# A change to a kernel

A Trainium2 kernel in raw Bass. Each change is traced through the code before it is run; then its result is given, and at the end why.

## The inputs

From the reference program:

~~~python
D_MODEL = 1024
BATCH = 1
SEQ = 512
DEPTH = 1
CHUNK = 64
Q_BLOCK = 128
CONV_DIM = D_MODEL // 2
CONV_WIDTH = 3
N_HEADS = 8
NOPE_DIM = 64
ROPE_DIM = 32
V_DIM = 64
Q_LORA = 384
KV_LORA = 256
ROPE_THETA = 10000.0
D_FF = 2816
PLE_DIM = 256
EPS = 1e-6
QK_DIM = NOPE_DIM + ROPE_DIM
SPLIT_SIZES = (CONV_DIM, CONV_DIM, CONV_DIM, Q_LORA, KV_LORA, ROPE_DIM, D_MODEL, D_MODEL)
N_IN = CONV_DIM * 3 + Q_LORA + KV_LORA + ROPE_DIM + 2 * D_MODEL
DEPTH_2 = 2
N_MIXERS = 3
EXPAND = 2
D_INNER = EXPAND * D_MODEL
GLA_HEADS = 4
GLA_DK = D_MODEL // GLA_HEADS
GLA_DV = D_INNER // GLA_HEADS
GLA_RANK = 16
GLA_GATE_NORM = 16.0
GLA_CHUNK = 64
DSA_HEADS = 16
DSA_HEAD_DIM = D_INNER // DSA_HEADS
IDX_HEADS = 8
IDX_DIM = 64
TOPK_MAX = 256
ATTN_SCALE = DSA_HEAD_DIM ** -0.5
INDEX_SCALE = (IDX_HEADS ** -0.5) * (IDX_DIM ** -0.5)
CONV_WIDTH_2 = 31
ROPE_THETA_2 = 500000.0
DSA_ROT_DIM = DSA_HEAD_DIM // 4
IDX_ROT_DIM = IDX_DIM // 4
ALPHA = (2 * DEPTH_2) ** 0.25
NORM_EPS = 1e-5
def setup_inputs(seed=0):
    out = dict(first_inputs(seed))
    for name, value in second_inputs(seed + 1).items():
        if name != "x":
            out[name + "_2"] = value
    return out
def setup_inputs(seed=0):
    import zlib
    import numpy as np
    out = dict(_drawn_inputs(seed))
    spreads = {}
    factors = {'g_q_lat': 8.0,
     'g_kv_lat': 7.359,
     'b_ffn_conv': 7.149,
     'gla_b_a_2': 7.194,
     'gla_gn_g_2': 8.0}
    for name, (base, spread) in spreads.items():
        noise = np.random.default_rng([zlib.crc32(name.encode()), seed]).standard_normal(out[name].shape)
        drawn = base * np.exp(spread * noise) if base else spread * noise
        out[name] = __import__('jax').numpy.asarray(drawn.astype(out[name].dtype))
    for name, factor in factors.items():
        out[name] = (out[name] * factor).astype(out[name].dtype)
    return out
~~~

## The kernel

This version passes the check below. Parts that the changes do not touch are left out, as marked.

~~~python
import numpy as np
from contextlib import ExitStack
import concourse.bass as bass
from concourse import mybir
F32 = mybir.dt.float32
F32R = mybir.dt.float32r
I32 = mybir.dt.int32
U32 = mybir.dt.uint32
ACT = mybir.ActivationFunctionType
ALU = mybir.AluOpType
P = 128
T = 512
QT = T // P
D = 1024
KD = D // P
# ... lines 16 to 20 left out
JF = DFF // P
# ... lines 22 to 27 left out
GH, GDK, GDV, GRANK = 4, 256, 512, 16
# ... lines 29 to 33 left out
DSA_SCALE = DHD ** -0.5
INDEX_SCALE = (IH ** -0.5) * (ID ** -0.5)
ALPHA = 4 ** 0.25
# ... lines 37 to 42 stand in the diff
          ("gla_a", 6), ("gla", 16 * GH - 4), ("ln1", 2), ("ple2", KD),
          ("idx", 7), ("dsa", 3 * DH),
          ("ln2", 2), ("ple3", KD)]
U0 = {}
_n = 0
for _name, _count in STAGES:
    U0[_name] = _n
# ... lines 50 to 52 left out
RAW = 4
SLOTS = 2
# ... lines 55 to 62 left out
def attn_unit(name):
    return U0["attn"] + ATTN_UNITS.index(name)
# ... lines 65 to 139 left out
    def __init__(self, sem, names, n=1):
        self.sem, self.names, self.n = sem, names, n
        self.per = len(names)
        self.credit = max(self.per, 1)
        self.total = self.credit + n * self.per
        self.next = 0
    def at(self, name, i=0):
        return i * self.per + (self.credit + self.names.index(name) + 1)
    def done(self, ins, name):
        assert self.names[self.next] == name, (self.names[self.next], name)
        self.next = (self.next + 1) % self.per
        ins.then_inc(self.sem, 1)
# ... lines 152 to 156 left out
def build(nc, ins, out):
    ctx = ExitStack()
    with ctx:
        def sb(name, shape, dt):
            return ctx.enter_context(nc.sbuf_tensor(name, shape, dt))
        def sem(name):
            return ctx.enter_context(nc.semaphore(name))
        raw = sb("raw", [P, RAW, 8 * P], F32)
        w_hi = sb("w_hi", [P, SLOTS, 8, P], F32R)
        w_lo = sb("w_lo", [P, SLOTS, 8, P], F32R)
        op_hi = sb("op_hi", [P, KD, T], F32R)
        op_lo = sb("op_lo", [P, KD, T], F32R)
        h = sb("h", [P, KD, T], F32)[:, :, :]
        area = nc.alloc_sbuf_tensor_at("area", [P, 2 * KD * T], F32R, offset=nc.sbuf_base)
        eb = sb("eb", [P, 2 * KD, T], F32)
# ... lines 172 to 178 stand in the diff
        row_parts = sb("row_parts", [P, 2 * QT], F32R)[:, :]
        row_mask = sb("row_mask", [P, 2 * QT], F32)[:, 0:QT]
        ones_r = nc.alloc_sbuf_tensor_at("ones_r", [P, P], F32R, offset=nc.sbuf_base + 4 * C0["tri"])[:, :]
        cst = sb("cst", [P, CONSTS], F32)
        gain = sb("gain", [P, GAINS], F32)
        st = sb("st", [P, 64], F32)
        ps = [ctx.enter_context(nc.psum_tensor(f"bank{b}", [P, T], F32)) for b in range(8)]
# ... lines 186 to 188 left out
        def gcol(name, i):
            return gain[:, bass.ds(G0[name] + i, 1)]
        ident, ones = const("ident"), const("ones")[:, 0:P]
        rs, acc, sq = fx[:, 0, :], fx[:, 1, :], fx[:, 2, :]
        total_hi, total_lo = total[:, 2 * T:3 * T], total[:, 0:T]
        row_home = {"lat": total[:, T:2 * T], "res1": total[:, 0:T], "ln2": total[:, 0:T]}
        def pair(at, n, x=r2):
# ... lines 196 to 202 left out
        ob_hi, ob_lo = pair(0, 4)
# ... lines 204 to 209 left out
        ya_hi, ya_lo = pair(8, 4)
        mix_hi, mix_lo = pair(16, 8)
        f_hi, f_lo = pair(0, HJ)
        p_hi, p_lo = pair(24, 2)
# ... lines 214 to 219 stand in the diff
        gv_hi, gv_lo = pair(8, 4)
        at_hi, at_lo = pair(16, 3)
        ga_hi, ga_lo = pair(22, 5)
        x2_hi, x2_lo = pair(0, 8)
        def oz_hi(n):
            return op_hi[:, n] if n < KD else x2_hi[:, n - KD]
        def oz_lo(n):
            return op_lo[:, n] if n < KD else x2_lo[:, n - KD]
# ... lines 228 to 292 left out
        landed = [sem(f"landed{r}") for r in range(RAW)]
        hi_ready = sem("hi_ready")
        half_hi, half_ready = sem("half_hi"), sem("half_ready")
        split_ready = sem("split_ready")
        unit_done = sem("unit_done")
# ... lines 298 to 305 left out
        v_in = [sem(f"v_in{k}") for k in range(2)]
        wi_in = sem("wi_in")
        turned_hi = sem("turned_hi")
# ... lines 309 to 314 stand in the diff
            S[name] = {"act": Steps(sem(f"act_{name}"), act, n), "dve": Steps(sem(f"dve_{name}"), dve, n),
                       "pe": Steps(sem(f"pe_{name}"), pe, n)}
        M8 = range(KD)
        stage("start", 1,
              [f"{a}{m}" for m in M8 for a in ("hi", "sq")] + ["sumh", "sqrt", "sin", "abs"],
              [f"{a}{m}" for m in M8 for a in ("lo", "acc") if (a, m) != ("acc", 0)]
              + ["pos", "suml", "ang0", "turn", "whole", "red1", "red2", "red3", "clip", "rs"],
              ["sum"])
        LB = range(5)
        stage("lat", 1,
              [f"sq{b}" for b in LB[:4]] + ["sqrt_q", "sq4", "hi0", "hi1", "sqrt_kv", "hi2", "turned", "hi3", "hi4", "cos"],
              ["z0", "z1", "z2", "acc1", "acc2", "z3", "quarter", "sin0", "mask", "rs_q", "high_q", "low_q", "rows_q", "z4", "n0", "n1", "acc4", "lo1", "n2", "lo0",
# ... lines 327 to 329 left out
        V4 = range(QT)
        stage("attn", 1,
              ["qf_0", "k0h", "k1h", "kh_0", "kh_1", "qh_0"] + [f"vh{t}" for t in V4] + sum([attn_act(p) for p in range(NH // 2)], []),
# ... lines 333 to 341 stand in the diff
              + [x for m in range(0, KD, 2) for x in ([f"hi{m}", f"hi{m + 1}"] if m else []) + [f"{a}{m + n}" for n in range(2) for a in ("k", "sq")]]
              + ["sqrt2", "row2"],
              ["rs"] + [x for m in range(0, KD, 2) for x in [f"{a}{m + n}" for n in range(2) for a in ("sc", "h")]
                        + [f"lo{m}", f"lo{m + 1}"] + [f"w{n}" for n in (m - 2, m - 1) if n > 0]] + [f"w{KD - 2}", f"w{KD - 1}", "rs2", "high2", "low2", "rows2"],
              ["e0", "sum", "e1", "root", "e2", "sum2", "turn2", "row2"])
        for half in (0, 1):
            stage(f"up{half}", HJ, ["g0", "ge", "v0", "hi"],
# ... lines 349 to 435 left out
        def ple_stage(name, t):
            first = ["g0", "g1", "hi0", "g2", "hi1", "t0", "g3", "hi2", "t1", "hi3", "t2", "t3"]
            late = [x for m in range(4, KD) for x in (f"g{m}", f"hi{m}", f"t{m}")]
# ... lines 439 to 452 left out
        for g, (n, first, end, tiles) in enumerate(index_groups()):
# ... lines 454 to 466 left out
            dsa_act += [f"oh_{x}" for x in dsa_late(n - DH + 2)]
        stage("dsa", 1, dsa_act,
              sum([dsa_slot(DSA_DVE, n) + [f"ol_{x}" for x in dsa_late(n - DH + 3)] for n in range(-3, DH)], []),
# ... lines 470 to 476 stand in the diff
        def ln_column(n):
            return st[:, 32 + 4 * n:36 + 4 * n]
        def row_column(bank):
# ... lines 480 to 492 left out
        def enter(eng, who, name, others=("act", "dve", "pe"), after=None):
            k = ORDER.index(name)
            if k:
                before = S[after or ORDER[k - 1]][who]
                eng.wait_ge(before.sem, before.total)
            mine = S[name][who]
            eng.sem_inc(mine.sem, mine.credit)
            for other in others:
                if other != who:
# ... lines 502 to 507 stand in the diff
                sp.dma_start(raw[:, r, :], ins["weights"][bass.ds(u, 1)].rearrange("a p n -> (a p) n")).then_inc(landed[r], 16)
            def load_attn(name, r):
                if name[0] == "c":
                    load_from(U0["attn"] + int(name[1:]) + NH, r)
                    return
                if name[0] == "h":
                    n = int(name[1:])
                    blocks = raw[:, r, 0:5 * P].rearrange("p (k n) -> p k n", n=P)
                    def columns(at, head, first, width, some, done):
                        source = ins["weights"][U0["attn"] + head, :, 0:5 * P].rearrange("p (k n) -> p k n", n=P)
                        sp.dma_start(blocks[:, some, at:at + width], source[:, some, first:first + width]).then_inc(done, 16)
# ... lines 519 to 532 left out
                for b in range(2):
                    o = (3 + int(name[1])) * P + b * VD
                    sp.dma_start(raw[:, r, 0:T].rearrange("p (a b n) -> p b a n", b=2, n=VD)[:, b], heads[:, b, :, o:o + VD]).then_inc(v_in[int(name[1])], 16)
            def load_dsa(u, name, r):
# ... lines 537 to 542 left out
                else:
# ... lines 544 to 546 left out
                    sp.dma_start(raw[:, r, :].rearrange("p (a n) -> p a n", a=2),
                                 ins["weights"][first:first + 2, :, o:o + 4 * P].rearrange("a p n -> p a n")).then_inc(landed[r], 16)
            def load_from(u, r):
                sp.dma_start(raw[:, r, :], ins["weights"][u]).then_inc(landed[r], 16)
            def load_rank(u, r):
                sp.dma_start(raw[0:32, r, :], ins["weights"][u, 0:32]).then_inc(landed[r], 16)
                for g in range(1, QT):
                    sp.dma_start(raw[32 * g:32 * g + 32, r, :], ins["weights"][u, 0:32]).then_inc(rank_in, 16)
            def load_index_keys(r):
                keys, weights = U0["idx"] + 3, U0["idx"] + 6
                blocks = raw[:, r, :].rearrange("p (k n) -> p k n", n=P)
                sp.dma_start(blocks[:, :, ID:ID + IH], ins["weights"][weights].rearrange("p (k n) -> p k n", n=P)[:, :, 0:IH]).then_inc(wi_in, 16)
                sp.wait_ge(wi_in, 16)
                sp.dma_start(blocks[:, :, 0:ID], ins["weights"][keys].rearrange("p (k n) -> p k n", n=P)[:, :, 0:ID]).then_inc(landed[r], 16)
# ... lines 561 to 564 left out
            sp.dma_start(raw[:, 0, 0:4 * P], ins["weights"][0, :, 0:4 * P]).then_inc(first_in, 16)
            sp.dma_start(h[:, 0], ins["x"][0]).then_inc(x_first, 16)
            sp.dma_start(raw[:, 0, 4 * P:8 * P], ins["weights"][0, :, 4 * P:8 * P]).then_inc(landed[0], 16)
# ... lines 568 to 573 left out
            early, late = C0["mla_bias"], C0["inv_freq"]
            sp.dma_start(cst[:, 0:early], ins["consts"][:, 0:early]).then_inc(cst_in, 16)
            sp.dma_start(cst[:, late:], ins["consts"][:, late:]).then_inc(cst_in, 16)
# ... lines 577 to 580 left out
            sp.dma_start(cst[:, early:late], ins["consts"][:, early:late]).then_inc(cst_rest, 16)
# ... lines 582 to 648 left out
            for who in ("act", "dve", "pe"):
                sp.wait_ge(end[who].sem, end[who].total)
            sp.wait_ge(out_sem, 16 * KD)
        @block.gpsimd
        def _(pool):
            values = [attn_unit("V0"), attn_unit("V1")]
            pairs = [attn_unit(f"h{n}") for n in range(0, NH, 2)]
            queries = [attn_unit(f"h{n}") for n in range(1, NH, 4)]
            def missing(u):
                return sum(x % RAW == u % RAW and u > x for x in values)
            halves = [*range(HALVED), *sorted(attn_unit(f"c{n}") for n in range(3 * JC)), U0["gla_a"]]
            def split_half(u, r):
# ... lines 661 to 663 left out
                pool.sem_inc(pool_held, 1)
                def part(at, end, hi_done, ready, count):
                    hi, lo = [w[:, s].rearrange("p k n -> p (k n)")[:, at:end] for w in (w_hi, w_lo)]
                    pool.tensor_scalar(hi, raw[:, r, at:end], 1.0, 0.0, ALU.mult, ALU.add).then_inc(hi_done, 1)
                    pool.wait_ge(hi_done, count)
                    pool.tensor_tensor(lo, raw[:, r, at:end], hi.bitcast(F32), ALU.subtract).then_inc(ready, 1)
# ... lines 670 to 674 left out
            def split(u, r, free, w=8 * P, at=0, done=None):
                s = r % SLOTS
                if free:
                    pool.wait_ge(unit_done, done or u - (SLOTS - 1))
                hi = w_hi[:, s].rearrange("p k n -> p (k n)")[:, at:w]
                lo = w_lo[:, s].rearrange("p k n -> p (k n)")[:, at:w]
                pool.sem_inc(pool_held, 1)
                pool.tensor_scalar(hi, raw[:, r, at:w], 1.0, 0.0, ALU.mult, ALU.add).then_inc(hi_ready, 1)
                pool.wait_ge(hi_ready, u + 1)
                pool.tensor_tensor(lo, raw[:, r, at:w], hi.bitcast(F32), ALU.subtract).then_inc(split_ready, 1)
            def split_turned_keys(u, r):
# ... lines 686 to 689 left out
                hi, both = [w[:, s].rearrange("p k n -> p (k n)") for w in (w_hi, w_lo)]
                pool.sem_inc(pool_held, 1)
                pool.tensor_scalar(hi, raw[:, r, :], 1.0, 0.0, ALU.mult, ALU.add).then_inc(hi_ready, 1)
                pool.tensor_scalar(of(both, 0), of(raw[:, r, :], 0), 1.0, 0.0, ALU.mult, ALU.add).then_inc(turned_hi, 1)
                pool.wait_ge(hi_ready, u + 1)
                pool.tensor_tensor(of(both, 1), of(raw[:, r, :], 0), of(hi.bitcast(F32), 0), ALU.subtract).then_inc(split_ready, 1)
            def split_rank_down(u, r):
                x = raw[:, r, :].rearrange("p (k n) -> p k n", n=P)[:, :, 0:32]
                hi, lo = rank_down[:, :, 0:32], rank_down[:, :, 32:64]
                pool.sem_inc(pool_held, 1)
                pool.tensor_scalar(hi, x, 1.0, 0.0, ALU.mult, ALU.add).then_inc(hi_ready, 1)
                pool.wait_ge(hi_ready, u + 1)
                pool.tensor_tensor(lo, x, hi.bitcast(F32), ALU.subtract).then_inc(split_ready, 1)
            def split_rank_up(u, r):
                pool.wait_ge(rank_in, 16 * (QT - 1))
                pool.sem_inc(pool_held, 1)
                pool.tensor_scalar(rank_up, raw[:, r, :], 1.0, 0.0, ALU.mult, ALU.add).then_inc(hi_ready, 1)
                pool.wait_ge(hi_ready, u + 1)
                rows = slice(32, 64)
                pool.tensor_tensor(rank_up[rows], raw[rows, r, :], rank_up[rows].bitcast(F32), ALU.subtract).then_inc(split_ready, 1)
                pool.wait_ge(split_ready, u + 1)
            first, rounds = -(-U0["mix"] // RAW), LOADS // RAW
            rank_round = gla_low_unit // RAW
            for u in range(first * RAW):
                r = u % RAW
                if u in values:
                    pool.wait_ge(v_in[values.index(u)], 32)
                    split(u, r, True, T)
                else:
# ... lines 719 to 721 left out
                    pool.wait_ge(landed[r], 16 * (u // RAW + 1 - missing(u)))
# ... lines 723 to 728 left out
                    if u == U0["lat"] + 5:
                        split_turned_keys(u, r)
                        continue
                    split(u, r, u >= SLOTS, 5 * P if u in pairs else 3 * P if u in queries else 8 * P, 4 * P if u in halves else 0)
            def split_rounds(some):
                with pool.Fori(*some) as k:
# ... lines 735 to 741 stand in the diff
                    pool.wait_ge(S["ple1"]["dve"].sem, S["ple1"]["dve"].at("sqb"))
                    split_half(u, u % RAW)
                    split(u, u % RAW, False, at=4 * P)
# ... lines 745 to 747 left out
                elif u == gla_up_unit:
# ... lines 749 to 756 left out
            for u in range(ln1_round * RAW, ln1_end * RAW):
                pool.wait_ge(landed[u % RAW], 16 * (u // RAW + 1 - missing(u)))
                split(u, u % RAW, True, at=4 * P if u == U0["ln1"] else 2 * P if u == U0["ln1"] + 1 else 0)
            split_rounds((ln1_end, rounds))
            for u in range(rounds * RAW, LOADS):
                pool.wait_ge(landed[u % RAW], 16 * (u // RAW + 1 - missing(u)))
                split(u, u % RAW, True)
        @block.tensor
        def _(pe):
            def split_mm(o, ah, al, bh, bl, start, stop, skip=False):
                pe.matmul(o, ah, bh, start=start, stop=False, skip_group_check=skip)
                pe.matmul(o, ah, bl, start=False, stop=False, skip_group_check=skip)
                return pe.matmul(o, al, bh, start=False, stop=stop, skip_group_check=skip)
            def blocks(o, s, kbs, xh, xl, stop=True, start=True):
                for n, (kb, k) in enumerate(kbs):
                    mm = split_mm(o, w_hi[:, s, kb], w_lo[:, s, kb], xh[:, k], xl[:, k],
                                  start and n == 0, stop and n == len(kbs) - 1)
                return mm
            def unit(u, parity, bank, xh=op_hi, xl=op_lo):
                pe.wait_ge(split_ready, u + 1)
                blocks(ps[bank][:, :], parity, [(k, k) for k in range(8)], xh, xl).then_inc(unit_done, 1)
# ... lines 778 to 788 left out
            def row(out, column, start=True):
# ... lines 790 to 797 left out
            def first_block():
                pe.wait_ge(half_hi, 1)
                pe.wait_ge(a.sem, a.at("hi0"))
                for m in range(4):
                    pe.matmul(ps[m][:, :], w_hi[:, 0, m], op_hi[:, 0], start=True, stop=False)
                pe.wait_ge(d.sem, d.at("lo0"))
# ... lines 804 to 828 left out
            z.done(pe.matmul(ps[4][:, :], still_tile, total_lo, start=False, stop=True), "sum")
# ... lines 830 to 848 left out
            z.done(row_spread(ps[7][:, :], "lat", still_tile), "root_q")
# ... lines 850 to 854 left out
            pe.wait_ge(d.sem, d.at("lo1"))
# ... lines 856 to 944 left out
            z.done(row_spread(ps[4][:, :], "lat", still_tile), "root_kv")
# ... lines 946 to 962 left out
            for p in range(NH // 2):
# ... lines 964 to 1005 left out
                mla_turn(3, y)
                mla_turn(2, y)
                conv_unit(c + 2, 5, 8)
# ... lines 1009 to 1041 stand in the diff
            pe.wait_ge(split_ready, u + 1)
# ... lines 1043 to 1049 stand in the diff
                u = U0["wo"] + m
                pe.wait_ge(split_ready, u + 1)
                if m >= 3:
                    pe.wait_ge(a.sem, a.at(f"sq{m - 3}"))
                unit(u, u % 2, m % 3, mix_hi, mix_lo)
            def ple_part(name, m, bank, xh, xl, parts=range(2)):
                z, u = S[name]["pe"], U0[name]
# ... lines 1057 to 1065 left out
            pe.wait_ge(split_ready, U0["res1"] + 1)
# ... lines 1067 to 1073 left out
            pe.wait_ge(d.sem, d.at("rs"))
# ... lines 1075 to 1107 left out
            blocks(ps[4][:, :], u % 2, [(KD - 1, KD - 1)], op_hi, op_lo, start=False).then_inc(unit_done, 1)
# ... lines 1109 to 1136 left out
                pe.wait_ge(up_d.sem, up_d.at("lo", HJ - 2))
# ... lines 1138 to 1153 left out
                                        pe.wait_ge(up_d.sem, up_d.at("lo", HJ - 1))
# ... lines 1155 to 1171 left out
                                    pe.wait_ge(up_d.sem, up_d.at("lo", HJ - 1))
# ... lines 1173 to 1208 left out
            pe.wait_ge(d.sem, d.at("rs"))
# ... lines 1210 to 1228 left out
            for half, x in enumerate(("sqa", "sqb")):
                pe.wait_ge(ple_d.sem, ple_d.at(x))
                total = column_sum(4, fx[:, 11, :], False, True, range(2 * half, 2 * half + 2))
            z.done(total, "sum")
            z.done(early_part(0, (1,)), "q0")
            pe.wait_ge(d.sem, d.at("rs"))
# ... lines 1235 to 1348 left out
            def gla_project(p, first=0, end=KD):
                oh, ol = gla_gated_out(p)
                name = "" if p == GH - 1 else f"_{p}"
                stage = S["ln1" if p == GH - 1 else "gla"]
# ... lines 1353 to 1431 left out
                pe.wait_ge(d.sem, d.at("rs"))
# ... lines 1433 to 1435 left out
            def ln_blockwise(u0, name):
                a, d = S[name]["act"], S[name]["dve"]
                n = len(ln_tiles(name))
                late = [(n - 2) % 3, (n - 1) % 3]
# ... lines 1440 to 1510 left out
            before_a, before = S["ple2"]["act"], S["ple2"]["dve"]
            a, d, z = enter(pe, "pe", "idx", ())
            u = U0["idx"]
            pe.wait_ge(before_a.sem, before_a.at("t1"))
# ... lines 1515 to 1687 left out
        def _(act):
            def hi(steps, name, o, i_):
                steps.done(act.activation(o, i_, ACT.Copy), name)
# ... lines 1691 to 1724 left out
            act.wait_ge(z.sem, z.at("sum"))
# ... lines 1726 to 1816 left out
            act.wait_ge(unit_done, attn_unit("V1") + 1)
            for t in range(QT):
                hi(a, f"vh{t}", av_hi[:, t], by_head(ps[3 + t][:, :]))
            for p in range(NH // 2):
# ... lines 1821 to 1861 left out
                mla_key_high(x + 2)
                mla_key_high(y + 2)
                mla_turned_high(3, y)
# ... lines 1865 to 1880 stand in the diff
            load_roots()
            def wo_out(m):
                a.done(act.activation(fbuf[:, m], ps[m % 3][:, :], ACT.Copy), f"f{m}")
# ... lines 1884 to 1887 left out
            for m in range(KD - 1):
                act.wait_ge(unit_done, U0["wo"] + m + 1)
                wo_out(m)
                wo_square(m)
            act.wait_ge(unit_done, U0["wo"] + KD)
# ... lines 1893 to 1905 left out
            act.wait_ge(z.sem, z.at("sum"))
# ... lines 1907 to 1923 left out
            for half in (0, 1):
                name = f"up{half}"
                a, d, z = enter(act, "act", name)
                def ffn_block(i, banks):
                    for n, x in enumerate("gv"):
# ... lines 1929 to 1932 left out
                        a.done(act.activation(fx[:, 5 + n, :], ps[banks + n][:, :], ACT.Identity, bias=gcol("b_ffn_conv", blk),
                                              scale=gcol("conv_ffn_w", blk + 4 * JF)), f"{x}0")
                        if n == 0:
                            act.wait_ge(d.sem, d.at("g2", i))
# ... lines 1937 to 1978 left out
                act.wait_ge(z.sem, z.at("sum"))
# ... lines 1980 to 2371 left out
        def _(dve):
            def lo(steps, name, o, src, high):
                steps.done(dve.tensor_tensor(o, src, high.bitcast(F32), ALU.subtract), name)
            def mul(steps, name, o, x, y):
                steps.done(dve.tensor_tensor(o, x, y, ALU.mult), name)
            def add(steps, name, o, x, y):
                steps.done(dve.tensor_tensor(o, x, y, ALU.add), name)
            def stt(steps, name, o, x, s, y, op0, op1):
                steps.done(dve.scalar_tensor_tensor(out=o, in0=x, scalar=s, in1=y, op0=op0, op1=op1), name)
            def sync(steps, name, i=0):
                dve.wait_ge(steps.sem, steps.at(name, i))
            def at(tile, i):
                return tile[:, bass.ds(i, 1), :].rearrange("p a t -> p (a t)")
# ... lines 2385 to 2477 left out
            lat = fx[:, 3:8, :]
# ... lines 2479 to 2484 left out
            def low_part(b):
                sync(a, f"hi{b}")
                o_hi, o_lo = (qn_hi[:, b], qn_lo[:, b]) if b < 3 else (kvn_hi[:, b - 3], kvn_lo[:, b - 3])
# ... lines 2488 to 2615 left out
            def conv_scaled(step, j):
# ... lines 2617 to 2619 left out
                dve.wait_ge(unit_done, attn_unit(f"c{n}") + 1)
# ... lines 2621 to 2643 left out
            for p in range(NH // 2):
# ... lines 2645 to 2689 left out
                mla_out_low(y)
                if p % 2 == 0:
                    mla_mask(0, x + 2)
# ... lines 2693 to 2721 stand in the diff
                    lo(d, f"pl{n}", o_lo[:, n], raws[n], o_hi[:, n])
            a, d, z = enter(dve, "dve", "wo")
            d.done(dve.tensor_copy(ones_r, ones), "ones")
# ... lines 2725 to 2765 left out
            for half in (0, 1):
                name = f"up{half}"
                a, d, z = enter(dve, "dve", name)
                def ffn_block(i, ready, banks):
                    for n, x in enumerate("gv"):
                        c, y = ps[banks + n], fx[:, 5 + n, :]
                        blk = i + (half * HJ + n * JF)
                        dve.wait_ge(unit_done, ready[n])
# ... lines 2774 to 2905 left out
            gate_a, gate_d = a, d
# ... lines 2907 to 3080 left out
            def layer_norm(name, k, ready, bank):
                a, d, z = enter(dve, "dve", name, ())
                total, squares, mean, spread_root = (ps[b][:, :] for b in LN_BANKS[name])
# ... lines 3084 to 3146 left out
                def low(m):
# ... lines 3148 to 3345 left out
def weight_units(a):
# ... lines 3347 to 3349 left out
        at = 0
# ... lines 3351 to 3359 left out
        for at, c, n in pieces:
# ... lines 3361 to 3399 left out
    for half in range(2):
        first = half * HJ
# ... lines 3402 to 3408 left out
        for m in range(0, KD, 2):
            both = np.concatenate([col(down, m * P), col(down, (m + 1) * P)], axis=1)
# ... lines 3411 to 3507 left out
~~~

## The check

Each version is built for the chip and then run in the instruction-level simulator with its race detector on. The run must end, and the outputs must be finite and agree with the reference within bounds. A version can fail by a data race, a semaphore race, a deadlock, NaN or inf, wrong values, a read of memory that it has not written, or a refusal by the build. The simulator fills memory that was never written with NaN and refuses most reads of bytes that still belong to an earlier tile.

## Change 1, to the kernel above

~~~diff
--- before.py
+++ after.py
@@ -37,6 +37,8 @@
 NORM_EPS = 1e-5
 MASKED = -1.0e30
 TAKEN = -3.0e38
+EARLY_HALF, LATE_HALF = slice(0, T // 2), slice(T // 2, T)
+SEVEN = 7
 STAGES = [("lat", 6), ("attn", NH - 2 + 3 * JC + 2), ("mix", 3 * KD), ("wo", KD), ("res1", 1),
           ("up0", 2 * HJ), ("down0", 12), ("up1", 2 * HJ), ("down1", 12),
           ("res2", 1), ("ple1", KD), ("res3", 1),
@@ -172,7 +174,7 @@
         ebuf = eb[:, 0:8, :]
         fbuf = eb[:, 8:16, :]
         r2 = sb("r2", [P, 32 * T], F32R)
-        total = nc.alloc_sbuf_tensor_at("total", [P, 3 * T], F32R, offset=nc.sbuf_base)
+        total = nc.alloc_sbuf_tensor_at("total", [P, 12 * T], F32R, offset=nc.sbuf_base)
         fx = sb("fx", [P, 12, T], F32)
         rope_cos = sb("rope_cos", [P, 3, T], F32)
         rope_sin = sb("rope_sin", [P, 3, T], F32)
@@ -214,6 +216,50 @@
         p_early_hi, p_early_lo = pair(0, 2)
         p_raw = [rope_cos[:, 0, :], rope_sin[:, 0, :]]
         p_again = [h[:, 0, :], rope_sin[:, 0, :]]
+        def half_tiles(x, first, n):
+            return x[:, first * T:(first + n) * T].rearrange("p (k t) -> p k t", t=T // 2)
+        def whole_tiles(x, first, n):
+            return x[:, first * T:(first + n) * T].rearrange("p (k t) -> p k t", t=T)
+        first_hi, first_lo = half_tiles(area, 0, 2), half_tiles(area, 2, 2)
+        third_hi, third_lo = half_tiles(area, 4, 2), half_tiles(area, 6, 2)
+        mixed_hi, mixed_lo = whole_tiles(area, 8, 4), whole_tiles(area, 12, 4)
+        GATED = range(2, KD)
+        def gate_unit(m):
+            return U0["mix"] + 3 * m
+        def seven_slot(m, t):
+            s = m % 2
+            at = ((s, 0), (s, 1), 1, 9, (1 - s, 0), (1 - s, 1), 1)[t]
+            if t in (2, 3, 6):
+                return [total[:, x * T:(x + 1) * T].rearrange("p (k n) -> p k n", n=P) for x in (at, at + 1)]
+            return w_hi[:, at[0], 4 * at[1]:4 * at[1] + 4], w_lo[:, at[0], 4 * at[1]:4 * at[1] + 4]
+        def seven_flat(m, t):
+            return [x.rearrange("p k n -> p (k n)") for x in seven_slot(m, t)]
+        def weight_quarter(m, row, column):
+            return raw[:, (gate_unit(m) + row) % RAW, column * T:(column + 1) * T]
+        def seven_source(m, t):
+            return (weight_quarter(m, 0, 0), ps[4][:, :], ps[5][:, :], weight_quarter(m, 0, 1), ps[4][:, :], ps[5][:, :], weight_quarter(m, 1, 1))[t]
+        def seven_tokens(t, k):
+            if t in (1, 4):
+                return (first_hi[:, k], first_lo[:, k]) if t == 1 else (third_hi[:, k], third_lo[:, k])
+            x = (op_hi[:, k], op_lo[:, k]) if t == 0 else (op_hi[:, 4 + k], op_lo[:, 4 + k]) if t in (3, 5) else (mixed_hi[:, k], mixed_lo[:, k])
+            some = LATE_HALF if t in (5, 6) else EARLY_HALF
+            return x[0][:, some], x[1][:, some]
+        both_bank, apart_bank = ps[1], ps[0]
+        def out_banks(m):
+            return (ps[6], ps[7]) if m % 2 else (ps[2], ps[3])
+        def gate_tiles(m):
+            return fx[:, 3 + 2 * (m % 2), :], fx[:, 4 + 2 * (m % 2), :]
+        kept_both = fx[:, 7, :]
+        def kept_late(m):
+            return fx[:, 8, LATE_HALF if m % 2 else EARLY_HALF]
+        def upper_tokens(j):
+            return fx[:, 1 + j % 2, :]
+        def lower_tokens(j):
+            return ps[j % 2]
+        def third_tokens(j):
+            return fx[:, 11, LATE_HALF if j % 2 else EARLY_HALF]
+        def mixed_tokens(j):
+            return fx[:, 9 + j % 2, :]
         rank_up = r2[:, 8 * T:10 * T]
         rank_down = r2[:, 10 * T:11 * T].rearrange("p (k n) -> p k n", n=64)
         go_hi, go_lo = pair(0, 4)
@@ -309,6 +355,7 @@
         keys_in, queries_in = sem("keys_in"), sem("queries_in")
         rank_in = sem("rank_in")
         pool_held, dve_held = sem("pool_held"), sem("dve_held")
+        sum_ready, part_hi, raw_part, sum_part, part_done = (sem(n) for n in ("sum_ready", "part_hi", "raw_part", "sum_part", "part_done"))
         cleared = sem("cleared")
         S = {}
         def stage(name, n, act, dve, pe):
@@ -333,9 +380,20 @@
               ["k0l", "k1l", "ss_0", "qc_0", "sw_0", "qa_0", "kl_0", "kl_1", "ct_0", "ql_0"] + [f"vl{t}" for t in V4]
               + sum([attn_period(ATTN_DVE, p) for p in range(NH // 2)], []),
               ["q_0"] + sum([attn_period(ATTN_PE, p) for p in range(NH // 2)], []))
-        stage("mix", KD // 2,
-              sum([[f"sa{x}", f"sb{x}", f"hi{x}"] for x in "ab"], []),
-              sum([[f"{a}{x}" for a in ("ga", "gb", "ma", "mb", "mx", "lo")] for x in "ab"], []), [])
+        TM = range(4)
+        stage("tmix", 1,
+              ["x0", "y0", "x1", "y1"] + [x for j in TM for x in [f"third{j}", f"first{j}", f"mixed{j}"] + ([f"x{j + 2}", f"y{j + 2}"] if j < 2 else [])],
+              [x for j in range(5) for x in ([f"t{n}{j}" for n in (3, 1, 2, 4)] if j < 4 else []) + ([f"{n}{j - 1}" for n in ("lthird", "lfirst", "lmixed")] if j else [])],
+              [])
+        mix_act, mix_dve = ["sa0", "sb0"], ["ga0", "gb0"]
+        for m in GATED:
+            mix_act += [f"sa{m - 1}", f"sb{m - 1}", f"k1{m}", f"k2{m}"] + ([f"hi{m - 1}", f"k5{m}"] if m > 2 else ["hi0", f"k5{m}", "hi1"])
+            mix_dve += [f"ga{m - 1}", f"gb{m - 1}"]
+            mix_dve += [f"{x}{m - 1}" for x in ("ma", "mb", "mx")] + [f"u{m}", f"lo{m - 1}", f"g{m}"] if m > 2 else [
+                "ma0", "mb0", "mx0", "u2", "lo0", "g2", "ma1", "mb1", "mx1", "lo1"]
+        mix_act += [f"sa{KD - 1}", f"sb{KD - 1}", f"hi{KD - 1}"]
+        mix_dve += [f"{x}{KD - 1}" for x in ("ga", "gb", "ma", "mb", "mx", "lo")]
+        stage("mix", 1, mix_act, mix_dve, [])
         stage("wo", 1, ["ph0", "ph1"] + [f"{a}{m}" for m in range(KD - 1) for a in ("f", "sq")] + [f"sq{KD - 1}", f"f{KD - 1}"],
               ["ones", "pl0", "pl1"] + [f"v{m}" for m in range(1, KD)], [])
         stage("res1", 1, ["e0", "sqrt", "e1", "hi0", "e2", "e3", "hi1"]
@@ -470,7 +528,7 @@
               sum([dsa_slot(DSA_PE, n) for n in range(-2, DH)], []))
         ln_stage("ln2")
         ple_stage("ple3", False)
-        ORDER = ["start", "lat", "attn", "mix", "wo", "res1", "up0", "rope", "down0", "up1", "down1", "res2",
+        ORDER = ["start", "lat", "attn", "tmix", "mix", "wo", "res1", "up0", "rope", "down0", "up1", "down1", "res2",
                  "ple1", "res3", "gla_a", "gla", "ln1", "ple2", "idx", "dsa", "ln2", "ple3"]
         value_rows, weight_rows = fx[:, 2, :], fx[0:IH, 1, :]
         LN_BANKS = {"ln1": (6, 5, 4, 5), "ln2": (7, 6, 5, 4)}
@@ -502,6 +560,13 @@
                     eng.wait_ge(S[name][other].sem, S[name][other].credit)
             return S[name]["act"], S[name]["dve"], S[name]["pe"]
         block = ctx.enter_context(nc.Block())
+        def gate_landed(u):
+            values = [attn_unit("V0"), attn_unit("V1")]
+            return landed[u % RAW], 16 * (u // RAW + 1 - sum(x % RAW == u % RAW for x in values))
+        def product_done(m, t):
+            return (part_done, (SEVEN - 1) * (m - GATED[0]) + t + 1) if t < SEVEN - 1 else (unit_done, gate_unit(m) + 2)
+        def parts_before(m, n):
+            return n * (m - GATED[0])
         @block.sync
         def _(sp):
             def load(u, r):
@@ -735,7 +800,26 @@
                     for r in range(RAW):
                         pool.wait_ge(landed[r], k * 16 + (16 - 16 * missing(first * RAW + r)))
                         split(k * RAW + r, r, True)
-            split_rounds((first, rank_round - 1))
+            split_rounds((first, gate_unit(GATED[0]) // RAW))
+            for m in GATED:
+                for t in (0, 3, 6):
+                    hi, lo = seven_flat(m, t)
+                    pool.wait_ge(part_hi, parts_before(m, SEVEN) + t + 1)
+                    low = pool.tensor_tensor(lo, seven_source(m, t), hi.bitcast(F32), ALU.subtract)
+                    if t < SEVEN - 1:
+                        low.then_inc(raw_part, 1)
+                    else:
+                        low.then_inc(split_ready, 2)
+                u = gate_unit(m) + 2
+                pool.sem_inc(hi_ready, 2)
+                pool.wait_ge(landed[u % RAW], 16 * (u // RAW + 1 - missing(u)))
+                pool.wait_ge(*product_done(m, 1))
+                split(u, u % RAW, False)
+            after = -(-U0["wo"] // RAW)
+            for u in range(U0["wo"], after * RAW):
+                pool.wait_ge(landed[u % RAW], 16 * (u // RAW + 1 - missing(u)))
+                split(u, u % RAW, True)
+            split_rounds((after, rank_round - 1))
             for u in range((rank_round - 1) * RAW, (rank_round + 2) * RAW):
                 pool.wait_ge(landed[u % RAW], 16 * (u // RAW + 1 - missing(u)))
                 if u == U0["gla_a"]:
@@ -1009,33 +1093,56 @@
                 mla_values(y)
             def mix_out(u, s, m):
                 pe.wait_ge(split_ready, u + 1)
-                blocks(ps[4 * m + 2][:, :], s, [(k, k) for k in range(4)], ya_hi, ya_lo)
-                blocks(ps[4 * m + 3][:, :], s, [(4 + k, k) for k in range(4)], ob_hi, ob_lo).then_inc(unit_done, 1)
-            def mix_pair(i):
-                for m in range(2):
-                    u = i * 6 + (U0["mix"] + 3 * m)
-                    if m:
-                        pe.wait_ge(d.sem, d.at("lob", i - 1))
-                    unit(u, m, 4 * m)
-                    unit(u + 1, 1 - m, 4 * m + 1)
-                    mix_out(u + 2, m, m)
-                pe.wait_ge(d.sem, d.at("loa", i))
+                ya_bank, ob_bank = out_banks(m)
+                blocks(ya_bank[:, :], s, [(k, k) for k in range(4)], ya_hi, ya_lo)
+                blocks(ob_bank[:, :], s, [(4 + k, k) for k in range(4)], ob_hi, ob_lo).then_inc(unit_done, 1)
+            def seven(m, t, out, start=False, stop=False):
+                hi, lo = seven_slot(m, t)
+                if t == 6:
+                    pe.wait_ge(split_ready, gate_unit(m) + 2)
+                elif t in (0, 3):
+                    pe.wait_ge(raw_part, parts_before(m, 2) + t // 3 + 1)
+                else:
+                    pe.wait_ge(sum_part, parts_before(m, 4) + {1: 1, 2: 2, 4: 3, 5: 4}[t])
+                for k in range(4):
+                    x_hi, x_lo = seven_tokens(t, k)
+                    mm = split_mm(out, hi[:, k], lo[:, k], x_hi, x_lo, start and k == 0, stop and k == 3, True)
+                if t < SEVEN - 1:
+                    mm.then_inc(part_done, 1)
+                else:
+                    mm.then_inc(unit_done, 2)
+            def gate_pair(m):
+                both, early, late = both_bank[:, EARLY_HALF], apart_bank[:, EARLY_HALF], apart_bank[:, LATE_HALF]
+                seven(m, 0, both, start=True)
+                seven(m, 1, late, start=True)
+                pe.wait_ge(a.sem, a.at(f"k1{m}"))
+                seven(m, 2, both)
+                seven(m, 3, early)
+                pe.wait_ge(a.sem, a.at(f"k2{m}"))
+                seven(m, 4, both)
+                pe.wait_ge(a.sem, a.at(f"k5{m}"))
+                seven(m, 5, late, stop=True)
+                pe.wait_ge(d.sem, d.at(f"u{m}"))
+                seven(m, 6, both, stop=True)
             u = U0["mix"]
             pe.wait_ge(split_ready, u + 3)
             blocks(ps[4][:, :], u % 2, [(k, k) for k in range(2)], op_hi, op_lo, stop=False)
             attn_d = d
-            a, d, z = enter(pe, "pe", "mix", ())
+            a, d, z = enter(pe, "pe", "mix", (), "attn")
             blocks(ps[4][:, :], u % 2, [(k, k) for k in range(2, KD)], op_hi, op_lo, start=False).then_inc(unit_done, 1)
             unit(u + 3, (u + 3) % 2, 5)
             pe.wait_ge(attn_d.sem, attn_d.at(f"clo_{JC - 1}"))
             for m in range(2):
                 mix_out(u + 4 + m, (u + m) % 2, m)
-            pe.wait_ge(d.sem, d.at("loa", 0))
-            with pe.Fori(1, KD // 2) as i:
-                mix_pair(i)
+            tokens_d = S["tmix"]["dve"]
+            pe.wait_ge(tokens_d.sem, tokens_d.total)
+            for m in GATED:
+                pe.wait_ge(d.sem, d.at(f"gb{m - 1}"))
+                gate_pair(m)
+                pe.wait_ge(d.sem, d.at(f"lo{m - 2}"))
+                mix_out(gate_unit(m) + 2, m % 2, m)
             mix_d = S["mix"]["dve"]
-            mix_last = KD // 2 - 1
-            pe.wait_ge(mix_d.sem, mix_d.at("loa", mix_last))
+            pe.wait_ge(mix_d.sem, mix_d.at(f"gb{KD - 1}"))
             a, d, z = enter(pe, "pe", "wo", ())
             early, late = [(k, k) for k in range(KD - 1)], [(KD - 1, KD - 1)]
             u = U0["wo"]
@@ -1043,7 +1150,7 @@
             blocks(ps[0][:, :], u % 2, early, mix_hi, mix_lo, stop=False)
             pe.wait_ge(split_ready, u + 2)
             blocks(ps[1][:, :], (u + 1) % 2, early[:2], mix_hi, mix_lo, stop=False)
-            pe.wait_ge(mix_d.sem, mix_d.at("lob", mix_last))
+            pe.wait_ge(mix_d.sem, mix_d.at(f"lo{KD - 1}"))
             blocks(ps[0][:, :], u % 2, late, mix_hi, mix_lo, start=False).then_inc(unit_done, 1)
             blocks(ps[1][:, :], (u + 1) % 2, early[2:] + late, mix_hi, mix_lo, start=False).then_inc(unit_done, 1)
             for m in range(2, KD):
@@ -1865,16 +1972,79 @@
                 mla_turned_high(2, y)
                 mla_query_high(x + 2)
                 mla_out_high(y)
-            a, d, z = enter(act, "act", "mix")
+            attn_d, attn_z = d, z
+            a, d, z = enter(act, "act", "mix", ("dve", "pe"), "attn")
+            ta, td, tz = enter(act, "act", "tmix", (), "attn")
             load_p(ins["p"])
-            with act.Fori(0, KD // 2) as i:
-                for m, x in enumerate("ab"):
-                    for n, g in enumerate(("a", "b")):
-                        act.wait_ge(d.sem, d.at(f"g{g}{x}", i))
-                        t = fx[:, 3 + 2 * m + n, :]
-                        a.done(act.activation(t, t, ACT.Sigmoid), f"s{g}{x}")
-                    act.wait_ge(d.sem, d.at(f"mx{x}", i))
-                    hi(a, f"hi{x}", mix_hi[:, bass.ds(i * 2 + m, 1), :].rearrange("p a t -> p (a t)"), ps[4 * m + 3][:, :])
+            def tokens_in(j):
+                if j >= 2:
+                    act.wait_ge(td.sem, td.at(f"lfirst{j - 2}"))
+                ta.done(act.activation(upper_tokens(j), h[:, j], ACT.Copy, scale=gcol("g_mix_pre", j)), f"x{j}")
+                act.wait_ge(*((td.sem, td.at(f"t4{j - 2}")) if j >= 2 else (d.sem, d.at(f"g{'ab'[j]}0"))))
+                ta.done(act.activation(lower_tokens(j)[:, :], h[:, 4 + j], ACT.Copy, scale=gcol("g_mix_pre", 4 + j)), f"y{j}")
+            def tokens_high(j):
+                for x, ready, o, src in (("third", "t3", third_hi[:, j], third_tokens(j)), ("first", "t1", first_hi[:, j], upper_tokens(j)[:, LATE_HALF]),
+                                         ("mixed", "t4", mixed_hi[:, j], mixed_tokens(j))):
+                    act.wait_ge(td.sem, td.at(f"{ready}{j}"))
+                    hi(ta, f"{x}{j}", o, src)
+            def gate_sigmoid(m):
+                for t, g in zip(gate_tiles(m), "ab"):
+                    act.wait_ge(d.sem, d.at(f"g{g}{m}"))
+                    a.done(act.activation(t, t, ACT.Sigmoid), f"s{g}{m}")
+            def mixed_high(m):
+                act.wait_ge(d.sem, d.at(f"mx{m}"))
+                hi(a, f"hi{m}", mix_hi[:, m], out_banks(m)[1][:, :])
+            def seven_high(m, t):
+                first = m == GATED[0]
+                if t in (0, 1):
+                    act.wait_ge(*((unit_done, gate_unit(m) - 1) if first else product_done(m - 1, 4 + t)))
+                elif t in (4, 5):
+                    act.wait_ge(unit_done, gate_unit(m))
+                elif t == 6:
+                    act.wait_ge(*product_done(m, 2))
+                elif first:
+                    act.wait_ge(td.sem, td.total)
+                else:
+                    act.wait_ge(*product_done(m - 1, 6 if t == 2 else 3))
+                if t in (0, 3, 6):
+                    act.wait_ge(*gate_landed(gate_unit(m) + t // 6))
+                else:
+                    act.wait_ge(sum_ready, parts_before(m, 4) + {1: 2, 2: 2, 4: 3, 5: 4}[t])
+                act.activation(seven_flat(m, t)[0], seven_source(m, t), ACT.Copy).then_inc(part_hi, 1)
+            def seven_kept(name, m, t, o, x):
+                act.wait_ge(*product_done(m, t))
+                a.done(act.activation(o, x, ACT.Copy), f"{name}{m}")
+            act.wait_ge(attn_d.sem, attn_d.total)
+            tokens_in(0)
+            tokens_in(1)
+            gate_sigmoid(0)
+            act.wait_ge(attn_z.sem, attn_z.total)
+            for j in range(4):
+                tokens_high(j)
+                if j < 2:
+                    tokens_in(j + 2)
+            for m in GATED:
+                seven_high(m, 0)
+                if m == GATED[0]:
+                    gate_sigmoid(m - 1)
+                    seven_high(m, 1)
+                else:
+                    seven_high(m, 1)
+                    gate_sigmoid(m - 1)
+                seven_high(m, 2)
+                seven_high(m, 3)
+                both = both_bank[:, EARLY_HALF]
+                seven_kept("k1", m, 0, kept_both[:, EARLY_HALF], both)
+                seven_high(m, 4)
+                seven_high(m, 5)
+                seven_kept("k2", m, 2, kept_both[:, LATE_HALF], both)
+                mixed_high(m - 1 if m > GATED[0] else m - 2)
+                seven_kept("k5", m, 3, kept_late(m), apart_bank[:, LATE_HALF])
+                seven_high(m, 6)
+                if m == GATED[0]:
+                    mixed_high(m - 1)
+            gate_sigmoid(KD - 1)
+            mixed_high(KD - 1)
             a, d, z = enter(act, "act", "wo")
             act.wait_ge(unit_done, U0["wo"])
             split_p(a, 2, p_early_hi)
@@ -2693,29 +2863,90 @@
                     mla_mask(1, x + 2)
                 sync(a, f"chi_{p}")
                 lo(d, f"clo_{p}", ya_lo[:, p], conv_y, ya_hi[:, p])
-            a, d, z = enter(dve, "dve", "mix")
-            def mix_column(i, m, x, gate_a, gate_b, both):
-                u = i * 6 + U0["mix"]
-                ga, gb = fx[:, 3 + 2 * m, :], fx[:, 4 + 2 * m, :]
-                dve.wait_ge(unit_done, u + gate_a)
-                mul(d, f"ga{x}", ga, ps[4 * m][:, :], rs)
-                dve.wait_ge(unit_done, u + gate_b)
-                mul(d, f"gb{x}", gb, ps[4 * m + 1][:, :], rs)
-                dve.wait_ge(unit_done, u + both)
-                sync(a, f"sa{x}", i)
-                mul(d, f"ma{x}", ga, ps[4 * m + 2][:, :], ga)
-                sync(a, f"sb{x}", i)
-                mixed = ps[4 * m + 3][:, :]
-                mul(d, f"mb{x}", mixed, mixed, gb)
-                sync(d, f"mb{x}", i)
-                add(d, f"mx{x}", mixed, mixed, ga)
-                sync(a, f"hi{x}", i)
-                lo(d, f"lo{x}", at(mix_lo, i * 2 + m), mixed, at(mix_hi, i * 2 + m))
-            mix_column(0, 0, "a", 1, 2, 5)
-            mix_column(0, 1, "b", 3, 4, 6)
-            with dve.Fori(1, KD // 2) as i:
-                for m, x in enumerate("ab"):
-                    mix_column(i, m, x, 3 * m + 1, 3 * m + 2, 3 * m + 3)
+            attn_d = d
+            a, d, z = enter(dve, "dve", "mix", ("act", "pe"), "attn")
+            ta, td, tz = enter(dve, "dve", "tmix", (), "attn")
+            def gate_scaled(m, ready_a, ready_b):
+                banks = (apart_bank, both_bank) if m != 1 else (ps[4], ps[5])
+                for g, x, bank, ready in zip("ab", gate_tiles(m), banks, (ready_a, ready_b)):
+                    dve.wait_ge(*ready)
+                    mul(d, f"g{g}{m}", x, bank[:, :], rs)
+            def mix_both(m):
+                (x, y), (ya_bank, ob_bank) = gate_tiles(m), out_banks(m)
+                dve.wait_ge(unit_done, U0["mix"] + 5 + m if m < 2 else gate_unit(m) + 3)
+                sync(a, f"sa{m}")
+                mul(d, f"ma{m}", x, ya_bank[:, :], x)
+                sync(a, f"sb{m}")
+                mul(d, f"mb{m}", ob_bank[:, :], ob_bank[:, :], y)
+                sync(d, f"mb{m}")
+                add(d, f"mx{m}", ob_bank[:, :], ob_bank[:, :], x)
+            def mix_low(m):
+                sync(a, f"hi{m}")
+                lo(d, f"lo{m}", mix_lo[:, m], out_banks(m)[1][:, :], mix_hi[:, m])
+            def tokens_mixed(j):
+                upper, lower, third, mixed = upper_tokens(j), lower_tokens(j), third_tokens(j), mixed_tokens(j)
+                sync(ta, f"y{j}")
+                td.done(dve.tensor_tensor(third, lower[:, LATE_HALF], upper[:, LATE_HALF], ALU.subtract), f"t3{j}")
+                td.done(dve.tensor_tensor(upper[:, LATE_HALF], upper[:, LATE_HALF], upper[:, EARLY_HALF], ALU.subtract), f"t1{j}")
+                sync(td, f"t1{j}")
+                td.done(dve.tensor_tensor(mixed[:, EARLY_HALF], lower[:, LATE_HALF], upper[:, LATE_HALF], ALU.subtract), f"t2{j}")
+                sync(td, f"t2{j}")
+                td.done(dve.tensor_tensor(mixed[:, LATE_HALF], lower[:, EARLY_HALF], mixed[:, EARLY_HALF], ALU.subtract), f"t4{j}")
+            def tokens_low(j):
+                for x, o_lo, src, o_hi in (("third", third_lo[:, j], third_tokens(j), third_hi[:, j]), ("first", first_lo[:, j], upper_tokens(j)[:, LATE_HALF], first_hi[:, j]),
+                                           ("mixed", mixed_lo[:, j], mixed_tokens(j), mixed_hi[:, j])):
+                    sync(ta, f"{x}{j}")
+                    lo(td, f"l{x}{j}", o_lo, src, o_hi)
+            def seven_sum(m, n):
+                before = parts_before(m, 4)
+                if n == 0:
+                    dve.wait_ge(*gate_landed(gate_unit(m)))
+                    dve.wait_ge(*gate_landed(gate_unit(m) + 1))
+                elif n == 1:
+                    dve.wait_ge(sum_ready, before + 1)
+                o, x, y = ((ps[4], weight_quarter(m, 1, 0), weight_quarter(m, 1, 1)), (ps[5], ps[4][:, :], weight_quarter(m, 0, 0)),
+                           (ps[4], weight_quarter(m, 0, 0), weight_quarter(m, 1, 0)), (ps[5], weight_quarter(m, 0, 1), ps[5][:, :]))[n]
+                dve.wait_ge(sum_part, before + n - 2 + 1 if n >= 2 else before)
+                dve.tensor_tensor(o[:, :], x, y, ALU.subtract if n else ALU.add).then_inc(sum_ready, 1)
+            def seven_low(m, t):
+                hi, lo = seven_flat(m, t)
+                dve.wait_ge(part_hi, parts_before(m, SEVEN) + t + 1)
+                dve.tensor_tensor(lo, seven_source(m, t), hi.bitcast(F32), ALU.subtract).then_inc(sum_part, 1)
+            gate_scaled(0, (unit_done, U0["mix"] + 1), (unit_done, U0["mix"] + 2))
+            for j in range(5):
+                if j < 4:
+                    tokens_mixed(j)
+                if j:
+                    tokens_low(j - 1)
+            for m in GATED:
+                if m == GATED[0]:
+                    gate_scaled(m - 1, (unit_done, U0["mix"] + 3), (unit_done, U0["mix"] + 4))
+                    sync(d, f"gb{m - 1}")
+                seven_sum(m, 0)
+                seven_sum(m, 1)
+                if m > GATED[0]:
+                    gate_scaled(m - 1, (d.sem, d.at(f"g{m - 1}")), product_done(m - 1, 6))
+                seven_low(m, 1)
+                seven_sum(m, 2)
+                seven_low(m, 2)
+                seven_sum(m, 3)
+                seven_low(m, 4)
+                mixed = m - 1 if m > GATED[0] else m - 2
+                mix_both(mixed)
+                seven_low(m, 5)
+                dve.wait_ge(*product_done(m, 4))
+                sync(a, f"k5{m}")
+                add(d, f"u{m}", both_bank[:, LATE_HALF], both_bank[:, EARLY_HALF], kept_late(m))
+                mix_low(mixed)
+                dve.wait_ge(*product_done(m, 5))
+                sync(a, f"k2{m}")
+                add(d, f"g{m}", apart_bank[:, :], apart_bank[:, :], kept_both)
+                if m == GATED[0]:
+                    mix_both(m - 1)
+                    mix_low(m - 1)
+            gate_scaled(KD - 1, (d.sem, d.at(f"g{KD - 1}")), product_done(KD - 1, 6))
+            mix_both(KD - 1)
+            mix_low(KD - 1)
             def split_p(a, d, o_hi=p_hi, o_lo=p_lo, raws=p_raw):
                 for n in range(2):
                     sync(a, f"ph{n}")
~~~

### Trace

1. The hunks in order.
 - Constants `EARLY_HALF`, `LATE_HALF`, `SEVEN`.
 - `total` widens from 3T to 12T at `offset=nc.sbuf_base`, an overlay.
 - Helpers: views of `area`, `seven_slot`, `seven_source`, `seven_tokens`, bank and `fx` names.
 - Five semaphores: `sum_ready`, `part_hi`, `raw_part`, `sum_part`, `part_done`.
 - Stages `tmix` and `mix` with n=1, plus `ORDER`.
 - `gate_landed`, `product_done`, `parts_before`.
 - Pool: a loop over `GATED`, then the `wo` units, then rounds.
 - PE: `seven`, `gate_pair`, and the waits before `wo`.
 - ACT: tokens, highs, kept copies. DVE: tokens, sums, lows, gates.

2. Overlays. `area` sits at the `sbuf_base` taken after `h`, so `eb` (2·KD·T fp32) backs its 16T columns. `first` uses 0-1T, 2-3T; `third` 4-5T, 6-7T; `mixed` 8-11T, 12-15T. They fill `area` without overlap. `total` sits at the base before `fx` (12T fp32), so its 12T fits `fx` exactly. `seven_slot` uses `total` tiles 1,2 (t=2, 6) and 9,10 (t=3), that is `fx` 1,2 and 9,10. Those also hold `upper_tokens` (1,2) and `mixed_tokens` (9,10). For m=2, t=2 and t=3 wait `td.total`, after every token read. `fx` 0 is `rs`, 3-6 the gates, 7 kept, 8 kept_late, 11 third: no clash.

3. Weight slots, m=2 (s=0). t=0 takes slot 0 first half, t=1 slot 0 second half, t=4 slot 1 first half, t=5 slot 1 second half. Does the output unit land in the right slot? `mix_out(gate_unit(m)+2, m%2, m)` reads slot m%2, and pool's `split` uses `r % SLOTS` with u=U0mix+3m+2. U0["mix"] = 6 + (NH-2+3JC+2) = 6+8+12 = 26, with NH=8 and JC=4. For m=2, u=34, slot 0 = m%2. For m=3, u=37, slot 1. Parity holds. `split` at u overwrites slot s, that is t=0 and t=1; pool waits `product_done(m,1)`, and PE order puts product 0 before 1. The Trainium skill says matmuls complete in program order.

4. Which units has the pool loop left before it? gate_unit(2)=32, 32//4=8, so `split_rounds((first, 8))` with first=ceil(26/4)=7 covers units 28..31; units 26, 27 come in the earlier loop. Then GATED uses 32..49, and U0["wo"]=50. `after`=13, so units 50, 51 are explicit and rounds follow from 13. Counts are continuous.

5. Counters. `hi_ready` must reach u+1 inside each `split`, before its low; `sem_inc(hi_ready,2)` precedes unit 34, giving 34, and the split makes 35. Are units 28..31 complete then? Pool waited on each. `split_ready` gets +2 from low t=6, making 34, then 35. `unit_done`: `mm.then_inc(unit_done, 2)` at t=6 gives gate_unit+2=34, then `mix_out` gives 35. `product_done(m,6)` = gate_unit+2, consistent. The wait `unit_done ≥ gate_unit(m)` (t=4, 5) means unit 31 done, which read slot 1 (u+5, s=1). For t=0, 1 at m=2, `gate_unit-1`=31 done means unit 30, slot 0, done. Good.

6. `wo` unit 50 uses slot 0 and waits `unit_done ≥ 49`, meaning m=7's products (gate_unit 47, +2 = 49). At m=7, s=1, so slot 0 held t=4, 5: products done. Unit 51 (slot 1) waits 50, after `mix_out` of m=7. Closed.

7. `part_hi` order. ACT issues 0,1,2,3,4,5,6 and each adds 1; waits use 7(m-2)+t+1. ACT is strict FIFO with one incrementer. `part_done` is incremented by PE for t=0..5, six a column; `product_done` uses 6(m-2)+t+1. `raw_part` has two a column (t=0, 3): `t//3+1`=1, 2. `sum_part` has four: 1,2,4,5. `sum_ready` has four. All have a single incrementing engine.

8. Raw buffers: who reloads them? The sync reload lines for the mix range are left out; the raw release presumably rides on `split_ready` or `unit_done`, and load waits are not in the diff. The sources of t=0, 3, 6 are raw rows read by ACT, pool and DVE. If SP waits `split_ready ≥ u+1`, that rises by 2 only at low t=6. Earlier raw readers are: highs t=0, 3, 6 on ACT; lows t=0, 3 on pool (same queue, earlier); `seven_sum` n=0..3 on DVE. Low t=6 needs ACT's hi 6, which waits `product_done(m,2)` only. `seven_sum` n=2 and n=3 read `weight_quarter(m,0,0)`, `(1,0)`, `(0,1)`. Is sum 3 finished before low 6 ends? ACT issues hi 6 after hi 5, which waits `sum_ready ≥ before+4`, so sum 3 has completed. Closed.

9. Sum banks. Sum 0 writes ps[4]; sum 1 writes ps[5] from ps[4] and raw: one PSUM input. Sum 2 overwrites ps[4] with raw inputs after `sum_part ≥ before+1`; low 1 read ps[4]. ACT's hi 1 read it before, as low 1 waits `part_hi`. Hi 1 waits `sum_ready` of 2, so DVE's sum 1 has finished reading ps[4] before ACT reads it. Does DVE then touch ps[4] while ACT does? Between sum 1 and low 1 come only gate products. Hi 2 reads ps[5] while DVE runs low 1 and sum 2, on ps[4]: different banks. Sum 3 writes ps[5] after `before+2`, low 2. Hi 4 reads ps[4] at `sum_ready` 3; sum 3 is in ps[5]. Hi 5 reads ps[5] at 4; low 4 reads ps[4]. For m=3, sum 0 waits `sum_part ≥ before`=4, low 5 of m=2, which is after ACT. Sum 0 of m=2 writes ps[4] after `sync gb1`, whose gates read ps[4], ps[5]. Closed.

10. PE against readers of banks 0 and 1. `seven(m,0)` writes both_bank early; late `start=True` on ps[0] late half clears only the bits of ps[0]. `seven(m,3,early)` has no start: bits clear, so it overwrites at first and then adds. In `both_bank`, product 0 has start and later products accumulate in the early half. The late half is written only by DVE. Product 2 waits k1 (ACT reading ps[1]). Product 3 writes ps[0], and nobody reads it then. Product 4 writes ps[1] after k2, which read it. Product 5 writes ps[0] after k5, which read ps[0] after product 3. DVE's `u` touches ps[1] after product 4 and product 6 waits `u`. DVE's `g` touches ps[0] after product 5. During product 6 on ps[1], `g` is on ps[0] and reads `fx` 7. Closed.
 Does ACT's k5, waiting product 3, meet product 4? k5 reads ps[0], product 4 writes ps[1]: separate.
 ACT's `k1` is ps[1] after product 0, while product 1 writes ps[0]. Closed.
 `u` has in0 and in1 `both_bank[:, LATE_HALF], both_bank[:, EARLY_HALF]`.

11. Operand legality of that `add`. `add(d, f"u{m}", both_bank[:, LATE_HALF], both_bank[:, EARLY_HALF], kept_late(m))` has signature o, x, y: o is PSUM late, x PSUM early, y SBUF. One PSUM input. `g`: PSUM plus `fx`. `tokens_mixed`: `lower` PSUM and the rest SBUF. `mb`, `mx`: one PSUM each. Sum 3: raw minus ps[5], one. All legal. Pool's t=0, 3, 6 sources are raw, so no PSUM reaches Pool.

12. Algebra (Winograd). With weights A11=q00 (row 0 column 0), A12=q01, A21=q10, A22=q11: S1=A21+A22, S2=S1−A11, S3=A11−A21, S4=A12−S2. Tokens: upper halves B11 (early), B12 (late); lower B21, B22. T1=B12−B11, T2=B22−T1, T3=B22−B12, T4=B21−T2 (signed). Products: P1=A11·B11, S1·T1, S2·T2, A12·B21, S3·T3, S4·B22, A22·T4. The code: t=0 A11 with op early tiles 0-3; t=1 S1 (ps[4]) with first; t=2 S2 with mixed early; t=3 A12 with lower early; t=4 S3 with third; t=5 S4 with lower late; t=6 A22 with mixed late. U1=P1+S2T2; both=U1+S3T3; C22=U2+P5; C21=U2+A22(B21−T2); C12=U1+P5+S4B22. C11=P1+A12B21. `both` after product 4 is U1+S3T3; u: late=both+k5(P5), after which product 6 finishes the early half = C21. `g`: ps[0] early = A12B21+P1, late = P5+S4B22+U1 = C12. Here k5 is ps[0] late after product 3, P5 only. The gates become ps[0] (C11, C12) and ps[1] (C21, C22), provided weight rows 0 and 1 of the pair are the K-halves' outputs in that arrangement: unit u as gate a, unit u+1 as gate b, each [p, k, n]. A12 pairing K tiles 4-7 matches column 1 of the row's unit. C rows = gates. The shape fits.

13. Do `op_hi` tokens agree with the `tmix` tokens `h * g_mix_pre`? The unseen start stage makes `op_hi` from `h` scaled by a gain; `g_mix_pre` is the one used in the mixer. `h` is not altered until `res1`. The `p_again` use of `h[:, 0]` comes later; `load_p` writes `rope_cos`, `rope_sin`.

14. Deadlock and token banks. `lower_tokens` are ps[0], ps[1]. y0 waits `ga0`, y1 waits `gb0`. At m=0 the banks are (apart=ps[0], both=ps[1])? `banks = (apart_bank, both_bank) if m != 1`; the m=0 PE writes were described by `unit(u, m, 4*m)`, but the new early PE code puts unit u in `ps[4]`, and u+3 in ps[5].

15. Resolving step 14. The early block names `u = U0["mix"]`, waits `split_ready, u + 3`, and matmuls into ps[4] with slot u%2, then `unit(u + 3,…, 5)`. Waiting u+3 for slot u%2 shows this block is unit u+2 (26+2=28, slot 0), which is gate a of m=1; unit u+3 is 29, gate b of m=1. Its `unit_done` is the third. Units 26, 27 are gates of m=0, done earlier in the attention loop, in banks 0 and 1 by the old `mix_column(0,0)` reading ps[0], ps[1]. `gate_scaled(1)` uses ps[4], ps[5], waiting +3 and +4. Consistent, and `mix_out(u+4+m)` gives 30, 31, with DVE waits +5, +6.

16. Bank pairs in `out_banks`: m=0 ps[2], ps[3]; m=1 ps[6], ps[7]. m=2 `mix_out` waits `lo0`; m=3 `lo1`. The gate tiles: `ga2` and `gb2` write `fx` 3, 4 during m=3, after `mx0` on DVE. `ma` writes `x` and `mx` reads it on the same engine without a wait on `ma` itself; `sync mb` covers both, since `mb` comes after `ma`.

17. Loop order check of `done`. mix DVE, m=2: ga1, gb1, ma0, mb0, mx0, u2, lo0, g2, ma1, mb1, mx1, lo1: `mix_both(0)` before `u2`, `mix_low(0)`, `g2`, then m-1. Matches. m=3: ga2, gb2, ma2.., u3, lo2, g3. Matches. ACT m=2: sa1, sb1, k12, k22, hi0, k52, hi1. Matches; m=3: sa2, sb2, k1, k2, hi2, k5. Matches. tmix ACT: x0 y0 x1 y1 sits before gate_sigmoid on a separate semaphore; j loop third, first, mixed, x, y. DVE: t3 t1 t2 t4 then lthird lfirst lmixed of j-1. Matches.

18. Cycles at m=3. ACT hi 0 needs product(2,4). Hi 1 needs product(2,5) and sums 0, 1 of m=3. DVE reaches them after `g2` and `lo1`; `lo1` needs ACT `hi1`, issued at the end of m=2. ACT sa2 needs ga2, gb2; gb2 needs product(2,6), needing `u2` and pool low 6, hence ACT hi 6 (m=2), issued before. At m=3, PE's `gate_pair(3)` waits `gb2`; between, `mix_out(34)` waits pool split and `lo0`. DVE's `mix_both(2)` waits unit 35, and PE produced it before `gate_pair(3)`. But ACT's `mixed_high(2)` precedes k5(3), and `u3` follows `mix_both(2)`: no loop. `seven_low(m,4)` needs ACT hi 4, which follows k1(3), product(3,0). Fine. Hi 6 (m=2) into `total` 1,2 waits product(2,2). Hi 2 (m=3) waits product(2,6). Closed.
 Bank race: `gate_scaled(2)` reads ps[0], ps[1]; PE waits gb2. `g2` in ps[0] done by its own wait.

19. `t1` in place overwrites `upper` late while `t3` reads it earlier: a same-engine write after read, with no wait between them. `x2` waits `lfirst0`, and t2 and other reads precede it on DVE. `third_tokens(2)` is rewritten by DVE t3 after `lthird0`, whose ACT read preceded. `mixed_tokens(2)` likewise after `lmixed0`. `t4` reads `mixed` early after `sync t2`. `y2` in ps[0] waits `t40`.
 Token writes to `eb` and `fx` 1,2,9,10 wait `attn` totals of DVE and PE.

20. Stage entry. The next `enter` for `wo` covers PE by `before.total`; `tmix` has empty PE, so its total is the credit 1, incremented in `enter`. PE never calls `enter` on tmix, and `mix`'s PE credit does come from its own call. Does any party wait on tmix's PE semaphore? Both tmix calls pass `others=()`, and `mix` uses `after="attn"`, so nobody does.

21. Weighing. The riskiest new access is the raw reload against DVE's sums, closed by hi 5's wait on `sum_ready` ahead of hi 6 and `split_ready`, with SP's waits left out. Counts, banks, slots and the Winograd sums all agree; residual doubt is the seven-product rounding and unseen reloads. The forecast is a pass.

Verdict before the run: it passes the check (chance of passing: 73 in 100).

### Result

The version passed the check. It also gave the right result on a Trainium2 chip.

## Why change 1 passed

A near version failed with a data race:

~~~text
RaceCondition: Single-core race (core 0)
READ(bank0) without proper synchronization with prior op WRITE(bank0) which is DVE instruction #403, but this READ is only synchronized with DVE instructions through #400.
Prior Instruction I-13421 : DVE TensorTensor wait:S[act_mix]>=79 out=[dt.float32@bank0_set:[[512, 128], [1, 512]]] in=[dt.float32@bank0_set:[[512, 128], [1, 512]], dt.float32@fx_set+3584:[[6144, 128], [1, 512]]] op=AluOpType.add  update:S[dve_mix]++1
[cut]
~~~

From that version to this one:

~~~diff
--- before.py
+++ after.py
@@ -2926,5 +2926,5 @@
                 seven_sum(m, 1)
                 if m > GATED[0]:
-                    gate_scaled(m - 1, product_done(m - 1, 5), product_done(m - 1, 6))
+                    gate_scaled(m - 1, (d.sem, d.at(f"g{m - 1}")), product_done(m - 1, 6))
                 seven_low(m, 1)
                 seven_sum(m, 2)
@@ -2945,5 +2945,5 @@
                     mix_both(m - 1)
                     mix_low(m - 1)
-            gate_scaled(KD - 1, product_done(KD - 1, 5), product_done(KD - 1, 6))
+            gate_scaled(KD - 1, (d.sem, d.at(f"g{KD - 1}")), product_done(KD - 1, 6))
             mix_both(KD - 1)
             mix_low(KD - 1)
~~~

The easiest place to break is the last column's read of bank 0. `add(d, f"g{m}", apart_bank[:, :], apart_bank[:, :], kept_both)` writes ps[0] on DVE, and `gate_scaled(KD - 1, ...)` then reads ps[0] on DVE with `mul`. The line that keeps it right is `gate_scaled(KD - 1, (d.sem, d.at(f"g{KD - 1}")), product_done(KD - 1, 6))`: the read waits for the add's own increment.

The near version waited on `product_done(KD - 1, 5)`, which shows only that PE finished product 5.

The message pins this. With 42 act names in "mix", `act_mix`>=79 is `k2` of m=7, and the add of bank0 with `fx_set+3584` (tile 7, `kept_both`) is `g7`. Product 5 follows `seven_low(m, 5)`; counting back from #403 through `lo6` and `u7` gives that instruction #400, exactly "only synchronized with DVE instructions through #400".

The rule comes from a skill page: the Trainium skill, on the Vector engine, states that its DRAIN does not make a same-engine read-after-write safe without a semaphore. The message shows the checker enforces it. The near version on a chip: not run.

The trace in hindsight. The forecast was right, but no step decided this risk. Step 18 touches it for an earlier column with "`g2` in ps[0] done by its own wait"; it never quotes the `g{KD - 1}` wait, and step 21 names the raw reload as riskiest.

Step 8: hi 6 "waits `product_done(m,2)` only" is false; it also waits `gate_landed(gate_unit(m) + t // 6)`.
Step 10: that `u` has both halves of `both_bank` as in0 and in1 is false; the late half is the output and the inputs are the early half and `kept_late(m)`, as step 11 says.
Step 14: "puts unit u in `ps[4]`" is false; step 15 corrects it to unit u+2 (28).
Step 18: "ACT sa2 needs ga2, gb2" is false in its second half; `sa2` waits for `ga2` alone, and `sb2` is the one that waits for `gb2`.
Step 20: the tmix PE credit "incremented in `enter`" is false; PE never enters tmix, as the same step goes on to say.

Steps 8 and 13 leaned on left-out reload and start-stage lines. The pass and the correct chip result settle those doubts, and the rounding doubt, for this run.

To carry over. When a DVE instruction reads a PSUM bank that an earlier DVE instruction updated in place, check that the wait covers that update and not merely the matmul that preceded it. Check the copy after the loop separately.
